# A change to a kernel

A Trainium2 kernel in raw Bass. Each change is traced through the code before it is run; then its result is given, and at the end why.

## The inputs

From the reference program:

~~~python
D_MODEL = 1024
BATCH = 1
SEQ = 512
DEPTH = 1
CHUNK = 64
QBLOCK = 128
SB_HEADS = 8
SB_HEAD_DIM = 64
SB_WIDTH = SB_HEADS * SB_HEAD_DIM
HG_HEADS = 8
HG_KDIM = 64
HG_VDIM = 64
HG_WIDTH = HG_HEADS * HG_KDIM
HG_VWIDTH = HG_HEADS * HG_VDIM
N_BRANCHES = 2
N_GROUPS = 4
EXPERTS_PER_GROUP = 4
N_EXPERTS = N_GROUPS * EXPERTS_PER_GROUP
TOP_K_INNER = 2
D_EXPERT = 512
IN_COLS = 3 * SB_WIDTH + 2 * HG_WIDTH + 2 * HG_VWIDTH + N_BRANCHES * D_MODEL
EPS = 1e-6
MEM_LEN = 256
RET_HEADS = 8
RET_DK = 64
RET_DV = 64
RET_CHUNK = 128
RET_WIDTH = RET_HEADS * RET_DV
RET_THETA_BASE = 10000.0
DIFF_HEADS = 4
DIFF_DQK = 64
DIFF_DV = 2 * DIFF_DQK
DIFF_WIDTH = DIFF_HEADS * DIFF_DV
Q_BLOCK = 128
MIX_WIDTH = RET_WIDTH + DIFF_WIDTH
RET_QK_COLS = RET_HEADS * RET_DK
DIFF_QK_COLS = DIFF_HEADS * 2 * DIFF_DQK
IN_SIZES = (RET_QK_COLS, RET_QK_COLS, RET_WIDTH, RET_WIDTH, DIFF_QK_COLS, DIFF_QK_COLS, DIFF_WIDTH)
XATTN_HEADS = 4
XATTN_DH = D_MODEL // XATTN_HEADS
def setup_inputs(seed=0):
    out = dict(first_inputs(seed))
    for name, value in second_inputs(seed + 1).items():
        if name != "x":
            out[name + "_2"] = value
    return out
def setup_inputs(seed=0):
    import zlib
    import numpy as np
    out = dict(_drawn_inputs(seed))
    spreads = {}
    factors = {'hg_norm_g': 3.816,
     'b_router_group': 3.286,
     'b_router_expert': 4.951,
     'diff_q_gain_2': 5.593,
     'diff_k_gain_2': 4.491,
     'diff_subln_2': 6.119,
     'group_scale_2': 4.301,
     'norm_x_2': 8.0,
     'norm_mem_2': 8.0,
     'xq_gain_2': 8.0,
     'xk_gain_2': 8.0,
     'norm_ffn_2': 13.956}
    for name, (base, spread) in spreads.items():
        noise = np.random.default_rng([zlib.crc32(name.encode()), seed]).standard_normal(out[name].shape)
        drawn = base * np.exp(spread * noise) if base else spread * noise
        out[name] = __import__('jax').numpy.asarray(drawn.astype(out[name].dtype))
    for name, factor in factors.items():
        out[name] = (out[name] * factor).astype(out[name].dtype)
    return out
~~~

## The kernel

This version passes the check below. Parts that the changes do not touch are left out, as marked.

~~~python
from contextlib import ExitStack
import itertools
import numpy as np
import concourse.bass as bass
from concourse import mybir
F32 = mybir.dt.float32
F32R = mybir.dt.float32r
I32 = mybir.dt.int32
U8 = mybir.dt.uint8
ALU = mybir.AluOpType
ACT = mybir.ActivationFunctionType
AX = mybir.AxisListType.X
P = 128
S_LEN = 512
D = 1024
NT = 4
KT = 8
NE = 16
CAP = 128
FT = 22
EPS = 1e-6
# ... lines 22 to 27 stand in the diff
HG_AT = 8
HG_EVERY = 2
HG_END = 2, 3, 3
HG_LEVEL = 1, 2, 1
HG_LAST = 1, 1, 1, 5
XA = 2, 3, 3, 4, 5, 4
XA_AT = 22
# ... lines 35 to 37 left out
RT_STEP = 2, 5, 20, 22, 23, 26, 28
DF = 3, 1, 3, 3, 2, 3, 3, 3, 7
TAIL = 4, 8, 12, 15
class Issued:
    def then_inc(self, *_):
        return self
class Counts:
    def __init__(self, sem):
        self.sem, self.known, self.now, self.n = sem, None, {}, {}
    def again(self):
        self.known, self.now, self.n = self.now, {}, {}
    def mark(self, name, *events, by=1):
        self.n[name] = self.n.get(name, 0) + by
        for e in events:
            assert e not in self.now, e
            self.now[e] = (name, self.n[name])
        return self.sem(name), by
    def at(self, event):
        if event is None or self.known is None:
            return None, 0
        name, value = self.known[event]
        return self.sem(name), value
    def newest(self, name):
        return self.sem(name), self.n.get(name, 0)
class Eng:
# ... lines 63 to 65 left out
    def wait_ge(self, sem, value):
        if self.e is not None and sem is not None and self.seen.get(sem.name, 0) < value:
            self.seen[sem.name] = value
            self.e.wait_ge(sem, value)
    def matmul(self, out, l, r, start, stop):
        return self.e.matmul(out, l, r, start=start, stop=stop) if self.e else Issued()
# ... lines 72 to 81 left out
    def ts(self, out, a, s1, s2, op0, op1=None):
        if not self.e:
            return Issued()
        if op1 is None:
            return self.e.tensor_scalar(out, a, s1, None, op0)
        return self.e.tensor_scalar(out, a, s1, s2, op0, op1)
# ... lines 88 to 103 left out
    def dma_start(self, out, in_):
        return self.e.dma_start(out, in_) if self.e else Issued()
# ... lines 106 to 125 left out
        for _ in gen:
# ... lines 127 to 138 left out
    def use(self, name):
        self.place[name] = len(self.uses)
        self.uses.append(name)
        return self.buf(name), self.old(name)
    def buf(self, use):
        return self.aps[self.place.get(use, 0) % len(self.aps)]
# ... lines 145 to 149 left out
        self.banks, self.groups = banks, groups
# ... lines 151 to 153 left out
        self.next, self.holder = {g: 0 for g in self.groups}, {}
    def use(self, group, name):
        of = self.groups[group]
        n = of[self.next[group] % len(of)]
        self.next[group] += 1
        old = self.holder.get(n)
        self.holder[n], self.place[name] = name, n
        return self.banks[n], None if old is None else ("free", old)
# ... lines 162 to 171 left out
        self.next, self.holder = dict(state[0]), dict(state[1])
# ... lines 173 to 188 left out
    for _ in range(n):
# ... lines 190 to 195 left out
    for _ in main:
# ... lines 197 to 200 left out
def drain(g):
    for _ in g:
        pass
def small_columns():
    at, where = 0, {}
# ... lines 206 to 212 left out
    at, where = 0, {}
# ... lines 214 to 219 left out
def const_arrays():
# ... lines 221 to 232 left out
    half = 32
# ... lines 234 to 246 left out
    masks = np.zeros((P, 8, P), np.float32)
# ... lines 248 to 256 left out
def _build(nc, t, ctx, force_dense):
    sems = {}
    def sem(name):
        if name not in sems:
            sems[name] = ctx.enter_context(nc.semaphore(name))
        return sems[name]
    counts = Counts(sem)
    at, mark, newest = counts.at, counts.mark, counts.newest
# ... lines 265 to 269 left out
    AH, AL = place("AH", 72, 16, F32R), place("AL", 88, 16, F32R)
# ... lines 271 to 279 left out
    def sb(name, cols, dt=F32):
# ... lines 281 to 286 left out
    cw, cn = const_columns()
    smalls = sb("smalls", sn)
    consts = sb("consts", cn)
    masks = sb("masks", 8 * P, U8)
# ... lines 291 to 296 left out
    psum = [ctx.enter_context(nc.psum_tensor(f"bank{i}", [P, 512], F32))[:, :] for i in range(8)]
    banks = Banks(psum, {"main": (0, 1, 2, 3), "zp": (4, 5), "tp": (6,), "op": (7,), "four": (0, 1, 2, 3), "three": (0, 1, 2), "row": (3,), "all": tuple(range(8))})
    rings = []
    def ring(aps, uses=()):
        rings.append(Ring(aps, uses))
        return rings[-1]
    def rest(kb, n):
        return REST[:, (kb - 104) * KB:(kb - 104 + n) * KB]
    def sc(name, j=None):
        a, n = sw[name]
        return smalls[:, a:a + n] if j is None else smalls[:, a + j:a + j + 1]
# ... lines 308 to 310 left out
    ident = cc("ident")
    st_at = [0]
    def stat(n):
        a = st_at[0]
        st_at[0] += n
        assert st_at[0] <= 3 * KB
        return st[:, a:a + n]
    def bc(ap, shape):
        return ap.to_broadcast(shape)
    def split(ap, n):
        w = ap.shape[1] // n
        return [ap[:, i * w:(i + 1) * w] for i in range(n)]
# ... lines 323 to 326 left out
    def cols(ap, j, n=P):
        return ap[:, j * n:(j + 1) * n]
# ... lines 329 to 331 left out
    slots, SEG, CH, WCH, gain_at = [], {}, [], [], {}
# ... lines 333 to 340 left out
    def plan_slot(i, src, nk, n, part):
        s = Slot()
        s.number, s.nk, s.n, s.part = len(slots), nk, n, part
        s.src = src
        s.ap, s.low = (x[i][:, 0:nk * n].rearrange("p (k n) -> p k n", k=nk) for x in (slot_mem, slot_low))
        taken[i] += 1
        s.i, s.landed, s.former, held[i] = i, 16 * taken[i], held[i], s
        slots.append(s)
        return s
    def plan_seg(name, w, n0, feat, n=512, nk=KT, k0=0, part=0, rows=4, turns=None, gain=None):
        SEG[name] = (len(CH), nk, n // P if feat else rows, feat)
# ... lines 352 to 358 stand in the diff
                CH.append((s, q))
    def plan_expert(w, nk):
        lines = w.rearrange("(p k) n -> p (k n)", k=nk)
        for half in range(2):
            src = lines[:, half * 2048:(half + 1) * 2048].rearrange("p (k n) -> p k n", k=4)
            s = plan_slot(expert_turns[sum(x.part == 1 for x in slots) % 8], src, 4, 512, 1)
# ... lines 365 to 373 stand in the diff
        plan_seg(f"bh{n}", t["w_branch_hg"][0], 512 * n, 1, nk=4)
    for n in range(2):
        plan_seg(f"wo{n}", t["w_out"][0], 512 * n, 0, turns=((4, 5), (7, 2))[n])
    xkv = t["xkv_2"][0]
    for n in range(2):
        plan_seg(f"xk{n}", xkv, 512 * n, 0, rows=2, turns=((0, 1), (6, 4))[n], gain=sc("nmem"))
# ... lines 380 to 386 left out
    moe_slots = [s for s in slots if s.part == 1]
    for n in range(2):
        plan_seg(f"xv{n}", xkv, 1024 + 512 * n, 0, part=2 + n, rows=2, gain=sc("nmem"), turns=((2, 0), (1, 3))[n])
    in_turn = itertools.cycle((1, 2, 0))
    for name, n0 in (("dq", 2048), ("dk", 2560), ("dv", 3072), ("rq", 0), ("rk", 512), ("rv", 1024), ("rg", 1536)):
        plan_seg(name, w_in2, n0, 0, part=3, gain=gains, turns=((2, 0), (1, 3))[name in ("dk", "rq", "rv")])
    for name, k in (("o2b", 4), ("o2a", 0)):
        for n in range(2):
            plan_seg(f"{name}{n}", t["w_out_2"][0], 512 * n, 0, nk=4, k0=k, part=3)
    for n in range(2):
        plan_seg(f"xq{n}", t["xq_2"][0], 512 * n, 0, part=3, gain=sc("nx"))
    for name, k in (("xoa", 0), ("xob", 4)):
        for n in range(2):
            plan_seg(f"{name}{n}", t["xo_2"][0], 512 * n, 0, nk=4, k0=k, part=3)
    for f in range(0, FT, 4):
        n = min(4, FT - f) * P
        plan_seg(f"fg{f}", t["w_gate_2"][0], f * P, 1, n=n, part=3, gain=sc("nffn"))
# ... lines 404 to 409 stand in the diff
    def high(c):
        return CHH[:, (c % 8) * 512:(c % 8) * 512 + CH[c][0].n]
    def low(c):
        s, q = CH[c]
        return s.low[:, q, :]
    def ends_slot(c):
        s, q = CH[c]
# ... lines 417 to 425 left out
    def steps_of(name, rows):
        _, nk, nj, _ = SEG[name]
# ... lines 428 to 433 left out
        return next(c for c in range(SEG["xk1"][0], SEG["xk1"][0] + KT) if c % 8 == place)
    def on_k(ap, k=KT):
        return ap.rearrange("p (k n) -> p k n", k=k)
    xd = t["x"][0].rearrange("(i p) d -> p i d", p=P)
    x3 = R1[:, :].rearrange("p (i d) -> p i d", i=NT)
    masks_f = rest(188, 4)
    hT = [on_k(x[:, :]) for x in (AH, AL)]
    q_sb, k_sb = by4(R2[:, 0:8 * KB]), by4(R2[:, 8 * KB:16 * KB])
    sig_s, sig_h = on_k(R1[:, :]), on_k(R2[:, :])
    q_hg, k_hg, cu, v_hg, g_hg = (four(120 + 8 * i) for i in range(5))
    y_hg = q_hg
    y_sb = [by4(x[:, :]) for x in (YH, YL)]
    y2 = [by4(x[:, :]) for x in (YH2, YL2)]
    v_sb = four(176)
    mhalf, ones = stat(8), stat(128)
    def norm_order(tag, nt, lag):
        out = []
        for n in range(nt + lag):
            out += [("sq", tag, n)] if n < nt else []
# ... lines 453 to 460 stand in the diff
    sbD = ring(split(rest(172, 4), 2), [("sbD", *x) for x in sb_items])
    lbw = stat(20)
    e0, e1, mx, lb, oml = (lbw[:, 4 * i:4 * i + 4] for i in range(5))
    EP = ring(split(rest(160, 4), 2), [("E", p, n) for p in range(4) for n in range(7)])
    KQ = ring(split(rest(164, 4), 2), [("K", p, n) for p in range(4) for n in range(7)])
    SCP = ring(split(rest(168, 8), 2), [("S", p) for p in range(4)])
    work = ring(split(rest(176, 8), 4) + split(rest(188, 4), 2),
                [(x, p) for p in range(4) for x in ("Q", "Kd", "Kt", "ST", "sq")])
    st_el, hg_ss = stat(16), stat(32)
    mgT = hT
# ... lines 471 to 473 left out
    scratch2, g2b = rest(124, 4), rest(120, 4)
# ... lines 475 to 527 left out
    fgb, lamb, lp = rest(168, 4), rest(192, 1), rest(193, 1)[:, 0:128]
# ... lines 529 to 568 left out
    def tensor(pe):
        def turn(tag, i, src, event, frees=None, by="pe_turned", group="main"):
            for half in range(2):
                b, old = banks.use(group, (tag, i, half))
                pe.wait_ge(*at(event))
                pe.wait_ge(*at(old))
                for k in range(4):
                    x = pe.transpose(cols(b, k), cols(src, 4 * half + k), ident)
                ev = [(tag, "t", i, half)]
                if half and frees:
                    ev.append(("free", frees))
                x.then_inc(*mark(by, *ev))
# ... lines 581 to 584 left out
        def seg(name, src, ready, way="", rows=False):
            c0, nk, nj, feat = SEG[name]
            bs = [banks.use("main", (way + name, j)) for j in range(nj)]
            for k, j in steps_of(name, rows):
                c = c0 + k
                hi, lo = high(c), low(c)
                b, old = bs[j]
                if k == 0:
                    pe.wait_ge(*at(old))
                pe.wait_ge(*at(ready(k, j)))
                pe.wait_ge(*at((way, "lo", c)))
                js = slice(j * P, (j + 1) * P)
                if feat:
                    l, r = (hi[:, js], lo[:, js]), [x[:, k, :] for x in src]
                else:
                    l, r = [x[:, k, js] for x in src], (hi, lo)
                pe.matmul(b[:, 0:r[0].shape[1]], l[0], r[0], k == 0, False)
                pe.matmul(b[:, 0:r[0].shape[1]], l[1], r[0], False, False)
                m = pe.matmul(b[:, 0:r[0].shape[1]], l[0], r[1], False, k == nk - 1)
                ev = []
                if k == nk - 1:
                    ev.append(("full", way + name, j))
                if j == nj - 1:
                    ev.append((way, "done", c))
                if ev:
                    m.then_inc(*mark("slot_free" if j == nj - 1 and ends_slot(c) else way + "pe_dense", *ev))
                yield
        def banks_for(group):
            banks.groups["main"] = banks.groups[group]
            return
            yield
        def rows_of(tag):
# ... lines 617 to 628 stand in the diff
            pe.wait_ge(*at(("q_sb", pr)))
            pe.wait_ge(*at(("k_sb", pr)))
            pe.wait_ge(*at(old))
            pe.matmul(z[:, 0:nk], q_sb[po:po + 64, pr, dg], k_sb[po:po + 64, pr, 0:nk], True, True).then_inc(
                *mark("pe_sb", ("sbz", h, i)))
            yield from pause(3 + SB[0] + SB[1])
# ... lines 635 to 638 left out
            for j in range(i + 1):
                x = pe.transpose(cols(b, j), cols(a, j), ident)
# ... lines 641 to 644 left out
            pe.wait_ge(*at(("v_sb", i)))
# ... lines 646 to 676 left out
        def hg_end(p):
# ... lines 678 to 688 left out
            pe.wait_ge(*at(("v_hg", 2)))
# ... lines 690 to 695 left out
            q, s, sp = work.buf(("Q", p)), work.buf(("ST", p)), SCP.buf(("S", p))
            pe.wait_ge(*at(("hgc", p, 7, 1)))
            pe.wait_ge(*at(("hgv", p)))
            pe.wait_ge(*at(("v_hg", 3)))
# ... lines 700 to 713 left out
            turn4(b, work.buf(("sq", p))).then_inc(*mark("pe_hg", ("hgy", p), ("free", ("sq", p))))
            yield
        hg_gen = staggered(hg_items(hg_begin, hg_level, hg_end), 4, HG_EVERY)
        gs1 = seg("gs1", hT, all_of("n1"))
        for _ in range(HG_AT):
# ... lines 719 to 776 left out
        for _ in pe.stepping(seg("wo1", mgT, lambda k, j: ("mg", k), rows=True)):
# ... lines 778 to 785 left out
        def k_turn(n, i):
# ... lines 787 to 789 left out
            turn4(b, kn[:, i, n * 512:(n + 1) * 512]).then_inc(*mark("pe_turned", ("kt", n, i)))
# ... lines 791 to 801 left out
        def seg_turned(name, src, ready, then, rows=False):
# ... lines 803 to 807 left out
        beside = {RT_STEP[0]: lambda: turn_row(3), RT_STEP[1]: lambda: logits(3), RT_STEP[2]: ranks,
# ... lines 809 to 811 left out
        for _ in pe.stepping(chain(seg_turned("xk0", mT, rows_of("nm"), lambda i: k_turn(0, i)), seg("xk1", mT, rows_of("nm")))):
# ... lines 813 to 818 left out
        def sparse():
            def times(bs, pairs, w0, n, events, between=None):
                for x in range(n):
# ... lines 822 to 824 left out
                    hi, lo = wide_high(w), wide_low(w)
# ... lines 826 to 922 left out
        for _ in pe.stepping(seg("xv1", mT, rows_of("nm"))):
# ... lines 924 to 927 left out
        def d_turn(x, i):
# ... lines 929 to 931 left out
            turn4(b, wp.buf(("wp", x, i))).then_inc(*mark("pe_turned", ("tp", x, i), ("free", ("wp", x, i))))
        drain(banks_for("three"))
        for x in ("dq", "dk"):
            drain(pe.stepping(seg_turned(x, h2, rows_of("n2"), lambda i, x=x: d_turn(x, i), rows=True)))
        def df_item(h, i):
# ... lines 937 to 965 left out
            pe.transpose(b[:, 0:P], wk.buf(("dn", h, i))[:, 0:P], ident).then_inc(
# ... lines 967 to 980 left out
        def rt_item(p):
# ... lines 982 to 997 left out
            for hh in range(2):
# ... lines 999 to 1005 left out
                m.then_inc(*mark("pe_rt", ("rs", p, hh)))
# ... lines 1007 to 1032 left out
        def q_turn(n, i):
# ... lines 1034 to 1036 left out
            turn4(b, wxs.buf(("wx", n, i))).then_inc(*mark("pe_turned", ("qt", n, i), ("free", ("wx", n, i))))
# ... lines 1038 to 1070 left out
        for _ in range(XA_AT):
            next(w3)
        interleave(w3, xa_gen)
        for i in range(NT):
            turn("n4", i, scratch5.buf(("cp", "n4", i)), ("n4", "c", i), ("cp", "n4", i))
# ... lines 1076 to 1081 left out
        banks.groups["main"] = (0, 1, 2, 3)
    def scalar(act):
        def own(x):
            x.then_inc(*mark("act_own"))
            act.wait_ge(*newest("act_own"))
        next_chunk = [0]
        def split_chunks(upto, way=""):
# ... lines 1089 to 1095 stand in the diff
                if c in gain_at:
                    act.wait_ge(*at("smalls"))
                    act.wait_ge(*at("gains") if s.part == 3 else (None, 0))
                    x = act.copy(high(c), raw(c), scale=gain_at[c])
                else:
                    x = act.copy(high(c), raw(c))
                x.then_inc(*mark(way + "act_hi", (way, "hi", c)))
                next_chunk[0] += 1
        def ahead(c, far):
            n = c
            while n < c + far and n + 1 < len(CH) and CH[n + 1][0].part == CH[c][0].part:
                n += 1
            return n
        def seg(name, evac=None, way="", rows=False, far=5):
            c0, nk, nj, _ = SEG[name]
            for k, j in steps_of(name, rows):
                if not rows and j == 0 or rows and j == nj - 1:
                    split_chunks(ahead(c0 + k, far), way)
                elif rows and j == 0:
                    split_chunks(min(ahead(c0 + k, far), c0 + 7), way)
                if evac and k == nk - 1:
                    evac(j)
                yield
        def evac_to(name, dst, at_, event, scale=1.0, after=None):
            def evac(j):
                act.wait_ge(*at(("full", name, j)))
                act.wait_ge(*at(after))
                act.copy(dst[:, at_ + j, :], banks.ap((name, j)), scale=scale).then_inc(
                    *mark("act_evac", (event, at_ + j), ("free", (name, j))))
            return evac
        def squares(tag, n, src, ring_, ss, event):
            b = ring_.buf(("sq", tag, n))
            act.wait_ge(*at(event))
            act.wait_ge(*at(ring_.old(("sq", tag, n))))
            act.activation(b, src, ACT.Square, accum=ss[:, n:n + 1]).then_inc(
                *mark("act_norm", (tag, "sq", n), ("free", ("sq", tag, n))))
        def hi_of(tag, i, half, dst):
            act.wait_ge(*at((tag, "t", i, half)))
            act.copy(dst[:, 4 * half:4 * half + 4, i * P:(i + 1) * P], by4(banks.ap((tag, i, half)))).then_inc(
                *mark("act_norm", (tag, "hi", i, half)))
        def norm_turn(of, ready, late=True):
            tag, nt, lag, rows, scratch, dst, ss, r = of
            waiting = []
            for n in range(nt + lag):
                if n < nt:
                    squares(tag, n, rows[n], scratch, ss, ready(n))
                if n >= lag:
                    i = n - lag
                    b = scratch.buf(("cp", tag, i))
                    act.wait_ge(*at((tag, "rs", i)))
                    act.wait_ge(*at(scratch.old(("cp", tag, i))))
                    act.copy(b, rows[i], scale=r[:, i:i + 1]).then_inc(*mark("act_norm", (tag, "c", i)))
                    waiting.append(i)
                    if len(waiting) > late:
                        k = waiting.pop(0)
                        for half in range(2):
                            hi_of(tag, k, half, dst[0])
            for k in waiting:
                for half in range(2):
                    hi_of(tag, k, half, dst[0])
        def head_squares(name, i, src, ring_):
            q = ring_.buf(("hn", name, i))
            act.wait_ge(*at((name, "c", i)))
# ... lines 1159 to 1177 stand in the diff
        def sb_item(h, i):
            nk = (i + 1) * P
            yield
            a, b = sbA.buf(("sbA", h, i))[:, 0:nk], sbB.buf(("sbB", h, i))[:, 0:nk]
            act.wait_ge(*at(("sbz", h, i)))
            act.wait_ge(*at(sbA.old(("sbA", h, i))))
# ... lines 1184 to 1195 left out
            if i == NT - 1:
                pr, po = h // 2, 64 * (h % 2)
                act.wait_ge(*at(("sbo", h, i)))
                act.copy(y_sb[0][po:po + 64, pr, :], psum[7][po:po + 64, :]).then_inc(*mark("act_sb", ("sbyh", h)))
        sb_gen = staggered([sb_item(h, i) for h, i in sb_items], SB[3], SB[4])
        def f_evac(f):
            act.wait_ge(*at(("full", "f_hg", f)))
            act.activation(cu[:, f, :], banks.ap(("f_hg", f)), ACT.Exp, scale=-1.0).then_inc(
# ... lines 1204 to 1212 left out
        for made, event, dst in (("qc", "qh", q_hg), ("gc", "gh", g_hg)):
            for i in range(4):
                act.wait_ge(*at((made, i)))
                act.activation(dst[:, i, :], dst[:, i, :], ACT.Silu).then_inc(*mark("act_hg", (event, i)))
# ... lines 1217 to 1229 left out
        def hg_end(p):
# ... lines 1231 to 1241 left out
            act.wait_ge(*at(work.old(("sq", p))))
            act.activation(work.buf(("sq", p)), banks.ap(("hgo", p)), ACT.Square).then_inc(*mark("act_hg", ("hgsq", p)))
            yield from pause(HG_LAST[p] + 2)
        hg_gen = staggered(hg_items(hg_begin, hg_level, hg_end), 4, HG_EVERY)
        gs1 = seg("gs1", evac_to("gs1", sig_s, 4, "gsc"))
        for _ in range(HG_AT):
# ... lines 1248 to 1256 left out
        def gates_on():
            while ends.n < 4:
                yield
            for first, made, event, dst in ((9, "gsc", "sigs", sig_s), (9 + KT, "ghc", "sigh", sig_h)):
                for f in range(KT):
                    def sig(made=made, event=event, dst=dst, f=f):
                        act.wait_ge(*at((made, f)))
                        act.activation(dst[:, f, :], dst[:, f, :], ACT.Sigmoid).then_inc(*mark("act_evac", (event, f)))
# ... lines 1265 to 1271 left out
        act.dma_start(g2b, t["ln2_row"].to_broadcast([P, D])).then_inc(*mark("d_g2", "g2b", by=16))
        act.dma_start(wr[:, :, 0:4], t["w_router_group"][0].rearrange("(k p) n -> p k n", p=P)).then_inc(*mark("d_wr", "wr", by=16))
        act.dma_start(wr[:, :, 4:20], t["w_router_expert"][0].rearrange("(k p) n -> p k n", p=P)).then_inc(*mark("d_wr2", "wr2", by=16))
        act.dma_start(bias[:, 0:4], t["b_router_group"].to_broadcast([P, 4])).then_inc(*mark("d_br", "br", by=16))
        act.dma_start(bias[:, 4:20], t["b_router_expert"].to_broadcast([P, 16])).then_inc(*mark("d_br2", "br2", by=16))
        def merged(half):
            def evac(j):
                f = 4 * half + j
                def hi():
                    act.wait_ge(*at(("mu", f)))
                    act.wait_ge(*at(("full", "gh1", 3)))
                    act.copy(mgT[0][:, f, :], sig_s[:, f, :]).then_inc(*mark("act_evac", ("mgh", f)))
                    if f == KT - 1:
                        act.wait_ge(*at(("full", "bh1", 3)))
                        act.dma_start(mem3, t["mem_2"][0].rearrange("(i p) d -> p i d", p=P)).then_inc(*mark("d_mem", "mem", by=16))
                        act.dma_start(x1, xd).then_inc(*mark("d_x2", "x again", by=16))
# ... lines 1288 to 1290 left out
        def keys_norm(n):
# ... lines 1292 to 1294 left out
            if n == 22:
                for i in range(2):
                    act.wait_ge(*at(("nm", "rs", i)))
                    act.wait_ge(*at(mscr.old(("cp", "nm", i))))
                    act.copy(mscr.buf(("cp", "nm", i)), mem3[:, i, :], scale=NM[7][:, i:i + 1]).then_inc(
                        *mark("act_norm", ("nm", "c", i)))
        n = 0
        for _ in act.stepping(seg("wo0")):
            n += 1
            keys_norm(n)
        def row_square(i):
            act.wait_ge(*at(("x1", i, 1)))
            act.wait_ge(*at(("rt", "sq", i - 1) if i else None))
# ... lines 1308 to 1313 left out
        def scaled_row(i):
            act.wait_ge(*at(("rt", "rs", i)))
            act.wait_ge(*at(("tn", i - 2) if i > 1 else None))
            act.copy(scaled[i % 2], x1[:, i, :], scale=rr[:, i:i + 1]).then_inc(*mark("act_norm", ("ts", i)))
        def store_row(i):
            act.wait_ge(*at(("tn", i)))
            act.dma_start(td3[:, i, :], tn[:, i, :]).then_inc(*mark(f"d_t{i}", ("td", i), by=16))
        n = 0
        for _ in act.stepping(seg("wo1", rows=True)):
# ... lines 1323 to 1352 left out
        beside = {2: last_row, 4: lambda: scaled_row(2), 8: lambda: scaled_row(3), 10: lambda: store_row(2),
# ... lines 1354 to 1356 left out
        for _ in act.stepping(chain(seg("xk0", keys_out, far=7),
                                    seg("xk1", far=7))):
# ... lines 1359 to 1481 left out
        for _ in act.stepping(seg("xv1", v_evac(1), far=3)):
# ... lines 1483 to 1538 left out
        def split_to(k, event, dst):
            act.wait_ge(*at(event))
            act.copy(dst, mixT[:, (k + 4) % 8, :]).then_inc(*mark("act_evac", ("mxh", k)))
# ... lines 1542 to 1562 left out
        def xa_item(h, i):
# ... lines 1564 to 1574 left out
            dst, at_ = (oT, 2 * h) if h < 2 else (halves(h2, 4), 2 * h - 4)
            for d in range(2):
# ... lines 1577 to 1579 left out
                act.copy(dst[0][:, at_ + d, :], banks.ap(("xo", h, d))).then_inc(*mark("act_xa", ("oTh", 2 * h + d)))
# ... lines 1581 to 1587 left out
        for _ in range(XA_AT):
# ... lines 1589 to 1606 left out
    def vector(dve):
# ... lines 1608 to 1611 left out
        def split_chunks(upto, way=""):
            while next_chunk[0] <= upto < len(CH) and CH[next_chunk[0]][0].part == CH[upto][0].part:
                c = next_chunk[0]
                dve.wait_ge(*at((way, "hi", c)))
                if c in gain_at:
                    dve.wait_ge(*at("smalls"))
                    x = dve.stt(low(c), raw(c), gain_at[c], high(c).bitcast(F32), ALU.mult, ALU.subtract)
                else:
                    x = dve.tt(low(c), raw(c), high(c).bitcast(F32), ALU.subtract)
                x.then_inc(*mark(way + "dve_lo", (way, "lo", c)))
                next_chunk[0] += 1
# ... lines 1623 to 1627 left out
        def seg(name, evac=None, way="", rows=False, far=5):
            c0, nk, nj, _ = SEG[name]
            for k, j in steps_of(name, rows):
                if not rows and j == 0 or rows and j == nj - 1:
                    split_chunks(ahead(c0 + k, far), way)
                elif rows and j == 0:
                    split_chunks(min(ahead(c0 + k, far), c0 + 7), way)
                if evac and k == nk - 1:
                    evac(j)
                yield
        def lo_of(tag, i, half, dst):
            at4 = slice(4 * half, 4 * half + 4), slice(i * P, (i + 1) * P)
            dve.wait_ge(*at((tag, "hi", i, half)))
            dve.tt(dst[1][:, at4[0], at4[1]], by4(banks.ap((tag, i, half))),
                   dst[0][:, at4[0], at4[1]].bitcast(F32), ALU.subtract).then_inc(
                *mark("dve_norm", (tag, "lo", i, half), ("free", (tag, i, half))))
        def norm_turn(of):
            for i in range(of[1]):
                for half in range(2):
                    lo_of(of[0], i, half, of[5])
        def head_norm(name, i, dst, ss, nh, w, ring_, after=None, by=None):
            if by:
                dve.wait_ge(*at(("full", name, i)))
                dve.wait_ge(*at(after))
                dve.wait_ge(*at(by[1]))
                dve.ts(dst, banks.ap((name, i)), by[0], None, ALU.mult).then_inc(
                    *mark("dve_evac", (name, "c", i), ("free", (name, i))))
            def sums():
                q = ring_.buf(("hn", name, i))
                dve.wait_ge(*at((name, "sq", i)))
                dve.reduce(ss, q[:, 0:512].rearrange("p (h v) -> p h v", v=w), ALU.add).then_inc(
                    *mark("dve_norm", (name, "sum", i), ("free", ("hn", name, i))))
                def scale():
                    d3 = dst.rearrange("p (h v) -> p h v", v=w)
                    dve.wait_ge(*at((name, "rs", i)))
                    dve.tt(d3, d3, ss.unsqueeze(2).to_broadcast([P, nh, w]), ALU.mult).then_inc(
                        *mark("dve_norm", (name, "n", i)))
                dve.postpone(PD[1], scale)
# ... lines 1666 to 1672 stand in the diff
        drain(seg("q_sb"))
        def k_evac(f):
            dve.wait_ge(*at(("full", "k_sb", f)))
# ... lines 1676 to 1682 stand in the diff
        dve.wait_ge(*at("lamb"))
        dve.tt(lp2, l4[:, 0:4:2, :], l4[:, 1:4:2, :], ALU.mult)
        own(dve.tt(mx, sc("lb0"), sc("lb1"), ALU.max))
        dve.reduce(lsum[:, 0:2], lp2, ALU.add).then_inc(*mark("dve_own", "lam_sum"))
        dve.tt(e0, sc("lb0"), mx, ALU.subtract)
        dve.tt(e1, sc("lb1"), mx, ALU.subtract).then_inc(*mark("dve_own", "lb_sub"))
        dve.wait_ge(*at("lb_exp"))
# ... lines 1690 to 1692 left out
        dve.ts(oml, lb, -1.0, 1.0, ALU.mult, ALU.add).then_inc(*mark("dve_own", "lb"))
# ... lines 1694 to 1696 left out
        dve.ts(lsum[:, 3:4], lsum[:, 2:3], -lam_init, None, ALU.add).then_inc(*mark("dve_norm", "nlam"))
        dve.stt(dgain, sc("gsc")[:, 4:8], 1.0 - lam_init, sc("subln").to_broadcast([P, 4]), ALU.mult, ALU.mult).then_inc(
            *mark("dve_norm", "dgain"))
        def sb_item(h, i):
# ... lines 1701 to 1709 left out
            dve.wait_ge(*at("ones"))
# ... lines 1711 to 1721 left out
        def f_evac(f):
            c = cu[:, f, :]
            def gate(n):
# ... lines 1725 to 1730 left out
                dve.ts(cols(k_hg[:, f, :], n), x, -1.0, 1.0, ALU.mult, ALU.add).then_inc(
# ... lines 1732 to 1745 left out
        def hg_level(p, n):
# ... lines 1747 to 1761 left out
            for hh in range(2):
                dst = by4(SCP.buf(("S", p))[:, hh * 512:(hh + 1) * 512])
# ... lines 1764 to 1766 left out
                dve.copy_predicated(dst, mk, by4(banks.ap(("hgs", p, n, hh)))).then_inc(
                    *mark("dve_hg", ("hgc", p, n, hh), ("free", ("hgs", p, n, hh))))
            yield
        def hg_end(p):
            Q, Kd, Kt, ST, sq = (work.buf((x, p)) for x in ("Q", "Kd", "Kt", "ST", "sq"))
# ... lines 1772 to 1801 left out
            dve.reduce(ss, sq.rearrange("p (a v) -> p a v", v=64), ALU.add).then_inc(*mark("dve_hg", ("hgr", p)))
# ... lines 1803 to 1808 left out
            dve.tt(by4(sq), by4(sq), g_hg[:, :, p * P:(p + 1) * P], ALU.mult).then_inc(*mark("dve_hg", ("hgn", p)))
            yield
            dve.wait_ge(*at(("hgy", p)))
            dve.ts(y_hg[:, p, :], banks.ap(("hgy", p)), sc("hgn", p), None, ALU.mult).then_inc(
# ... lines 1813 to 1815 left out
        gs1 = seg("gs1")
        for _ in range(HG_AT):
# ... lines 1818 to 1865 left out
        for _ in dve.stepping(seg("wo0", out_evac(0))):
# ... lines 1867 to 1874 left out
        for _ in dve.stepping(seg("wo1", out_evac(1), rows=True)):
# ... lines 1876 to 1994 left out
        beside = {3: last_row, 7: choose, 12: find_places, 16: find_flag, 17: find_rows, 20: lambda: ones_of(2),
# ... lines 1996 to 1998 left out
        for _ in dve.stepping(chain(seg("xk0", xk0_evac, far=7), seg("xk1", far=7))):
# ... lines 2000 to 2102 left out
        for _ in dve.stepping(seg("xv1", far=3)):
# ... lines 2104 to 2183 left out
        def split_to(k, dst):
            dve.wait_ge(*at(("mxh", k)))
            dve.tt(dst[1], mixT[:, (k + 4) % 8, :], dst[0].bitcast(F32), ALU.subtract).then_inc(*mark("dve_evac", ("mx", k)))
        def rt_item(p):
            yield from pause((RT[0] - 1) * p)
            kz, ST, sq = wkz.buf(("kz", p)), wst.buf(("rST", p)), wk_mem[p]
# ... lines 2190 to 2214 left out
            for hh in range(2):
                dve.wait_ge(*at(("rs", p, hh)))
                dve.wait_ge(*at(wkr.old(("rw", p, hh))))
                dve.stt(by4(wkr.buf(("rw", p, hh))), by4(banks.ap(("rs", p, hh))), cc("gneg")[:, 2 * p + hh:2 * p + hh + 1],
                        up, ALU.mult, ALU.mult).then_inc(*mark("dve_rt", ("rw", p, hh), ("free", ("rs", p, hh))))
# ... lines 2220 to 2222 left out
            dve.reduce(ss, sq.rearrange("p (a v) -> p a v", v=64), ALU.add).then_inc(*mark("dve_rt", ("rsum", p)))
# ... lines 2224 to 2226 left out
            dve.tt(sq.rearrange("p (a v) -> p a v", v=64), o.rearrange("p (a v) -> p a v", v=64),
                   ss.unsqueeze(2).to_broadcast([P, 8, 64]), ALU.mult).then_inc(*mark("dve_rt", ("rnn", p), ("free", ("ro", p))))
# ... lines 2229 to 2231 left out
            dve.tt(by4(sq), by4(sq), rg[:, :, p * P:(p + 1) * P], ALU.mult).then_inc(*mark("dve_rt", ("rn", p)))
            yield from pause(RT[4] + 1)
            dve.wait_ge(*at(("ry", p)))
            dve.ts(mixT[:, 4 + p, :], banks.ap(("ry", p)), sc("gsc", p), None, ALU.mult).then_inc(
# ... lines 2236 to 2251 left out
        drain(add_to_x("o2a", "x3", lambda i, n: ("x2b", i, n)))
# ... lines 2253 to 2269 left out
        def xa_item(h, i):
# ... lines 2271 to 2274 left out
            dve.ts(s[:, 1:2], s[:, 0:1], -0.0625, None, ALU.mult).then_inc(*mark("dve_xa", ("xm", h, i)))
# ... lines 2276 to 2280 left out
            dve.ts(w[:, 0:256], w[:, 0:256], s[:, 3:4], None, ALU.mult).then_inc(*mark("dve_xa", ("xp", h, i)))
# ... lines 2282 to 2292 left out
            dst, at_ = (oT, 2 * h) if h < 2 else (halves(h2, 4), 2 * h - 4)
# ... lines 2294 to 2302 left out
        for _ in range(XA_AT):
# ... lines 2304 to 2327 left out
    def gpsimd(pool):
        def rstd(r, ss, n, count, event, made, way=""):
            pool.wait_ge(*at(event))
            pool.ts(r, ss, 1.0 / count, EPS, ALU.mult, ALU.add).then_inc(*mark(way + "pool_own"))
            pool.wait_ge(*newest(way + "pool_own"))
            pool.tt(r, r, mhalf[:, 0:n], ALU.pow).then_inc(*mark(way + "pool_rstd", made))
        def head_rstd(name, i, ss, nh, w):
            pool.postpone(PD[0], lambda: rstd(ss, ss, nh, float(w), (name, "sum", i), (name, "rs", i)))
        def seg(name, evac=None, rows=False):
            nk = SEG[name][1]
            for k, j in steps_of(name, rows):
                if evac and k == nk - 1:
                    evac(j)
                yield
        def norm_rows(of):
            tag, nt, ss, r = of[0], of[1], of[6], of[7]
            for i in range(nt):
                rstd(r[:, i:i + 1], ss[:, i:i + 1], 1, 1024.0, (tag, "sq", i), (tag, "rs", i))
        pool.memset(mhalf, -0.5).then_inc(*mark("pool_own", "half"))
        pool.memset(ones, 1.0).then_inc(*mark("pool_own", "ones"))
# ... lines 2348 to 2354 stand in the diff
            if p < 2:
                pool.wait_ge(*at(("y_sb", 7)))
            pool.memset(SCP.buf(("S", p)), 0.0).then_inc(*mark("pool_hg", ("hgz", p)))
            yield
        def hg_level(p, n):
            if n < 7:
                w, h = LEVELS[n], LEVELS[n] // 2
# ... lines 2362 to 2396 left out
        pool.tensor_copy(token_no, ids_i[:, :].unsqueeze(2).to_broadcast([P, NT, 2])).then_inc(*mark("pool_own", "token_no"))
        pool.dma_start(tab[0:2048].rearrange("(s e) o -> s (e o)", e=NE), zer).then_inc(*mark("d_z", "tab0", by=16))
        norm_rows(NM)
        def gained_row(i):
            pool.wait_ge(*at("g2b"))
            pool.wait_ge(*at(("ts", i)))
# ... lines 2403 to 2410 left out
        def gather(e):
# ... lines 2412 to 2416 left out
            pool.gather(XG.buf(("xg", e)), tdram, rows).then_inc(*mark(f"d_xg{e % 2}", ("xg", e), by=16))
# ... lines 2418 to 2421 left out
        pool.wait_ge(*at(("nm", "lo", 1, 1)))
# ... lines 2423 to 2428 left out
        def sparse():
# ... lines 2430 to 2434 left out
            for i in range(NT):
                for c in range(2):
                    n = 2 * i + c
                    pool.scatter(tab, pos_i[:, n:n + 1], ids_i[:, i:i + 1]).then_inc(*mark(f"d_sc{n}", ("sc", n), by=16))
            for n in range(8):
                pool.wait_ge(*at(("sc", n)))
            pool.dma_start(idx_i[:, :], tab[0:2048].rearrange("(s e) o -> s (e o)", e=NE)).then_inc(*mark("d_idx", "idx", by=16))
# ... lines 2442 to 2446 left out
            for n in range(8):
                pool.gather(YB[n], odram, pos_i[:, n:n + 1]).then_inc(*mark(f"d_y{n}", ("yg", n), by=16))
        def dense():
# ... lines 2450 to 2452 left out
            for n in range(8):
                pool.memset(YB[n], 0.0).then_inc(sem(f"d_y{n}"), 16)
# ... lines 2455 to 2462 left out
        for _ in pool.stepping(seg("xv1")):
# ... lines 2464 to 2480 left out
        def rt_item(p):
# ... lines 2482 to 2488 left out
            rstd(rss[:, 8 * p:8 * p + 8], rss[:, 8 * p:8 * p + 8], 8, 64.0, ("rsum", p), ("rrs", p))
            yield
        drain(staggered([rt_item(p) for p in range(4)], 4))
        for i in range(NT):
            pool.postpone(2 + 4 * i, lambda i=i: rstd(rowx[:, i:i + 1], ssx[:, i:i + 1], 1, 1024.0, ("n3", "sq", i), ("rowx", i)))
        for n in range(2):
            drain(pool.stepping(seg(f"xq{n}", lambda i, n=n: head_rstd(
                f"xq{n}", i, qss[:, 8 * n + 2 * i:8 * n + 2 * i + 2], 2, 256), rows=True)))
# ... lines 2497 to 2517 stand in the diff
                sp.dma_start(od3[:, i, n * 512:(n + 1) * 512], xr[:, i, n * 512:(n + 1) * 512]).then_inc(
                    *mark(f"d_out{n}{i}", ("stored", i, n), by=16))
        for n in range(2):
            for i in range(NT):
                sp.wait_ge(*at(("stored", i, n)))
    def hg_items(begin, level, end):
# ... lines 2524 to 2529 left out
    def fork(eng, dense, sparse, again, *others):
# ... lines 2531 to 2545 left out
        for name in others:
            eng.wait_ge(sem("join_" + name), 1)
# ... lines 2548 to 2558 left out
    def _(e):
        tensor(Eng(e))
    @block.scalar
    def _(e):
        scalar(Eng(e))
    @block.vector
    def _(e):
        vector(Eng(e))
    @block.gpsimd
    def _(e):
        gpsimd(Eng(e))
    @block.sync
    def _(e):
# ... lines 2572 to 2575 left out
def layout(inputs):
# ... lines 2577 to 2591 left out
    c, m, _ = const_arrays()
# ... lines 2593 to 2607 left out
~~~

## The check

Each version is built for the chip and then run in the instruction-level simulator with its race detector on. The run must end, and the outputs must be finite and agree with the reference within bounds. A version can fail by a data race, a semaphore race, a deadlock, NaN or inf, wrong values, a read of memory that it has not written, or a refusal by the build. The simulator fills memory that was never written with NaN and refuses most reads of bytes that still belong to an earlier tile.

## Change 1, to the kernel above

~~~diff
--- before.py
+++ after.py
@@ -22,6 +22,8 @@
 NEG = -1.0e30
 KB = 256
 LEVELS = (128, 64, 32, 16, 8, 4, 2)
+FIRST_TURN = 4, 14, 20
+WARM = 10
 PD = 4, 5, 4, 4
 SB = 3, 5, 3, 6, 4
 GATE = 5
@@ -352,7 +354,7 @@
         for k in range(0, nk, 4):
             m = min(4, nk - k)
             src = w[(k0 + k) * P:(k0 + k + m) * P, n0:n0 + n].rearrange("(k p) n -> p k n", p=P)
-            s = plan_slot(turns[k // 4] if turns else next(in_turn) if part == 3 else len(slots) % 3, src, m, n, part)
+            s = plan_slot(turns[k // 4] if turns else next(in_turn), src, m, n, part)
             for q in range(s.nk):
                 if gain is not None:
                     gain_at[len(CH)] = gain[:, k + q:k + q + 1]
@@ -365,9 +367,12 @@
             WCH.append((s, 0))
             WCH.append((s, 2))
     w_in, w_in2 = t["w_in"][0], t["w_in_2"][0]
-    for n, (name, feat) in enumerate((("q_sb", 1), ("k_sb", 1), ("v_sb", 0), ("q_hg", 1), ("f_hg", 1), ("v_hg", 0),
-                                      ("g_hg", 0), ("gs0", 1), ("gs1", 1), ("gh0", 1), ("gh1", 1))):
-        plan_seg(name, w_in, 512 * n, feat, gain=sc("ln1"))
+    first_turns = {"v_sb": (0, 1), "q_sb": (2, 5), "k_sb": (0, 1)}
+    in_turn = itertools.cycle((2, 0, 1))
+    for n, (name, feat) in zip((2, 0, 1, *range(3, 11)), (
+            ("v_sb", 0), ("q_sb", 1), ("k_sb", 1), ("q_hg", 1), ("f_hg", 1), ("v_hg", 0), ("g_hg", 0),
+            ("gs0", 1), ("gs1", 1), ("gh0", 1), ("gh1", 1))):
+        plan_seg(name, w_in, 512 * n, feat, gain=sc("ln1"), turns=first_turns.get(name))
     for n in range(2):
         plan_seg(f"bs{n}", t["w_branch_sb"][0], 512 * n, 1, nk=4)
     for n in range(2):
@@ -404,6 +409,9 @@
         plan_seg(f"fu{f}", t["w_up_2"][0], f * P, 1, n=n, part=3, gain=sc("nffn"))
     for n in range(2):
         plan_seg(f"wd{n}", t["w_down_2"][0], 512 * n, 0, nk=FT, part=3)
+    def landed(c):
+        s, q = CH[c]
+        return (sem("w_first"), 16) if s.number == 0 and q < 2 else (sem(f"w_land{s.i}"), s.landed)
     def raw(c):
         s, q = CH[c]
         return s.ap[:, q, :]
@@ -453,8 +461,9 @@
             out += [("cp", tag, n - lag)] if n >= lag else []
         return out
     rows2 = [(i, half) for i in range(NT) for half in range(2)]
-    scratch1 = ring(split(rest(128, 24), 6), norm_order("n1", NT, 1))
-    N1 = ("n1", NT, 1, [x3[:, i, :] for i in range(NT)], scratch1, hT, stat(NT), stat(NT))
+    scratch1 = ring(split(rest(128, 24), 6), [("sq", "n1", i) for i in range(NT)] + [("cp", "n1", i) for i in range(2, NT)])
+    ss0, r0 = stat(NT), stat(NT)
+    diag = split(rest(160, 1), 2)
     sb_items = [(h, i) for h in range(8) for i in range(NT)]
     sbA = ring(split(rest(160, 6), 3), [("sbA", *x) for x in sb_items])
     sbB = ring(split(rest(166, 6), 3), [("sbB", *x) for x in sb_items])
@@ -617,12 +626,30 @@
             return lambda k, j: (tag, "lo", j, 1)
         def all_of(tag, nt=NT):
             return lambda k, j: (tag, "lo", nt - 1, 1)
+        def turn_scaled(i):
+            for half in range(2):
+                b, old = banks.use("zp", ("n1", i, half))
+                pe.wait_ge(*at(("x", i)))
+                pe.wait_ge(*at(("n1", "c", i)))
+                pe.wait_ge(*at(old))
+                for k in range(4):
+                    m = pe.matmul(cols(b, k), cols(x3[:, i, :], 4 * half + k), diag[i], True, True)
+                m.then_inc(*mark("pe_turned", ("n1", "t", i, half)))
+        def turn_first(i):
+            turn("n1", i, scratch1.buf(("cp", "n1", i)), ("n1", "c", i), ("cp", "n1", i), group="zp")
+        pe.wait_ge(*at("ones"))
+        for _ in range(WARM):
+            pe.matmul(psum[7][:, 0:P], ones, ones, True, True)
         pe.wait_ge(*at("ident"))
-        for i in range(NT):
-            turn("n1", i, scratch1.buf(("cp", "n1", i)), ("n1", "c", i), ("cp", "n1", i))
+        turn_scaled(0)
+        beside = dict(zip(FIRST_TURN, (lambda: turn_scaled(1), lambda: turn_first(2), lambda: turn_first(3))))
+        n = 0
+        for _ in seg("v_sb", hT, lambda k, j: ("n1", "lo", j, k // 4), rows=True):
+            n += 1
+            if n in beside:
+                beside[n]()
         drain(seg("q_sb", hT, all_of("n1")))
         drain(seg("k_sb", hT, all_of("n1")))
-        drain(seg("v_sb", hT, rows_of("n1")))
         def sb_item(h, i):
             pr, po, nk, dg = h // 2, 64 * (h % 2), (i + 1) * P, slice(i * P, (i + 1) * P)
             z, old = banks.use("zp", ("z", h, i))
@@ -1089,7 +1116,7 @@
             while next_chunk[0] <= upto < len(CH) and CH[next_chunk[0]][0].part == CH[upto][0].part:
                 c = next_chunk[0]
                 s = CH[c][0]
-                act.wait_ge(sem(f"w_land{s.i}"), s.landed)
+                act.wait_ge(*landed(c))
                 act.wait_ge(*at(done_before(c, way)))
                 if way == "sp_":
                     act.wait_ge(*at(("wdone", len(WCH) - 4 + c % 8 // 2)))
@@ -1159,19 +1186,31 @@
             act.wait_ge(*at(ring_.old(("hn", name, i))))
             act.activation(q[:, 0:512], src, ACT.Square).then_inc(*mark("act_norm", (name, "sq", i)))
         act.dma_start(smalls[:, :], t["smalls"]).then_inc(*mark("d_s", "smalls", by=16))
-        act.dma_start(x3[:, 0, :], xd[:, 0, :]).then_inc(*mark("d_x0", ("x", 0), by=16))
         act.dma_start(ident, t["consts"][:, 0:P]).then_inc(*mark("d_id", "ident", by=16))
-        for i in range(1, NT):
-            act.dma_start(x3[:, i, :], xd[:, i, :]).then_inc(*mark(f"d_x{i}", ("x", i), by=16))
-        act.dma_start(consts[:, P:cn], t["consts"][:, P:cn]).then_inc(*mark("d_c", "consts", by=16))
-        act.dma_start(masks_f, t["masks"]).then_inc(*mark("d_m", "masks_f", by=16))
-        act.dma_start(lamb, t["diff_lambda_2"].to_broadcast([P, 256])).then_inc(*mark("d_lam", "lamb", by=16))
-        norm_turn(N1, lambda i: ("x", i))
+        if act.e:
+            act.e.preload_act_table_set("natural_log_exp_and_others")
+        v0 = SEG["v_sb"][0]
+        squares("n1", 0, x3[:, 0, :], scratch1, ss0, ("x", 0))
+        squares("n1", 1, x3[:, 1, :], scratch1, ss0, ("x", 1))
+        split_chunks(v0)
+        hi_of("n1", 0, 0, hT[0])
+        split_chunks(v0 + 1)
+        hi_of("n1", 0, 1, hT[0])
+        split_chunks(v0 + 3)
+        hi_of("n1", 1, 0, hT[0])
+        split_chunks(v0 + 7)
+        hi_of("n1", 1, 1, hT[0])
+        squares("n1", 2, x3[:, 2, :], scratch1, ss0, ("x", 2))
+        squares("n1", 3, x3[:, 3, :], scratch1, ss0, ("x", 3))
+        n = 0
+        for _ in seg("v_sb", evac_to("v_sb", v_sb, 0, "v_sb"), rows=True):
+            n += 1
+            for i in (2, 3):
+                if n == FIRST_TURN[i - 1] + 1:
+                    for half in range(2):
+                        hi_of("n1", i, half, hT[0])
         drain(seg("q_sb", evac_to("q_sb", q_sb, 0, "q_sb", 0.125)))
         drain(seg("k_sb"))
-        drain(seg("v_sb", evac_to("v_sb", v_sb, 0, "v_sb")))
-        if act.e:
-            act.e.preload_act_table_set("natural_log_exp_and_others")
         act.wait_ge(*at("lb_sub"))
         act.activation(lbw[:, 0:8], lbw[:, 0:8], ACT.Exp).then_inc(*mark("act_evac", "lb_exp"))
         act.activation(lsum[:, 0:2], lsum[:, 0:2], ACT.Exp).then_inc(*mark("act_evac", "lam_exp"))
@@ -1666,7 +1705,22 @@
             dve.postpone(PD[0], sums)
         dve.wait_ge(*at("smalls"))
         dve.tt(gains, sc("fin"), sc("nmix"), ALU.mult).then_inc(*mark("dve_own", "gains"))
-        norm_turn(N1)
+        v0 = SEG["v_sb"][0]
+        split_chunks(v0)
+        lo_of("n1", 0, 0, hT)
+        split_chunks(v0 + 1)
+        lo_of("n1", 0, 1, hT)
+        split_chunks(v0 + 3)
+        lo_of("n1", 1, 0, hT)
+        split_chunks(v0 + 7)
+        lo_of("n1", 1, 1, hT)
+        n = 0
+        for _ in seg("v_sb", rows=True):
+            n += 1
+            for i in (2, 3):
+                if n == FIRST_TURN[i - 1] + 1:
+                    for half in range(2):
+                        lo_of("n1", i, half, hT)
         dve.wait_ge(*at("consts"))
         dve.wait_ge(*at("masks_f"))
         dve.tensor_copy(masks[:, :], masks_f).then_inc(*mark("dve_norm", "masks"))
@@ -1676,7 +1730,6 @@
             dve.tensor_copy(k_sb[:, f, :], banks.ap(("k_sb", f))).then_inc(
                 *mark("dve_evac", ("k_sb", f), ("free", ("k_sb", f))))
         drain(seg("k_sb", k_evac))
-        drain(seg("v_sb"))
         l4 = lamb.rearrange("p (a d) -> p a d", a=4)
         lp2 = lp.rearrange("p (a d) -> p a d", a=2)
         dve.wait_ge(*at("smalls"))
@@ -2348,7 +2401,15 @@
         pool.memset(seg01, 1.0).then_inc(*mark("pool_own"))
         pool.wait_ge(*newest("pool_own"))
         pool.memset(seg01[:, 0:512:128], 0.0).then_inc(*mark("pool_own", "seg01"))
-        norm_rows(N1)
+        for i in range(NT):
+            rstd(r0[:, i:i + 1], ss0[:, i:i + 1], 1, 1024.0, ("n1", "sq", i), ("n1", "rs", i))
+            pool.wait_ge(*at(("n1", "rs", i)))
+            if i < 2:
+                pool.wait_ge(*at("ident"))
+                dst, src = diag[i], ident
+            else:
+                dst, src = scratch1.buf(("cp", "n1", i)), x3[:, i, :]
+            pool.ts(dst, src, r0[:, i:i + 1], None, ALU.mult).then_inc(*mark("pool_norm", ("n1", "c", i)))
         ends = Steps()
         def hg_begin(p):
             pool.wait_ge(*at(SCP.old(("S", p))))
@@ -2497,21 +2558,35 @@
         pool.flush()
         norm_rows(N4)
     def sync(sp):
+        def load_rows(i):
+            sp.dma_start(x3[:, i, :], xd[:, i, :]).then_inc(*mark(f"d_x{i}", ("x", i), by=16))
+        load_rows(0)
+        load_rows(1)
+        late = {4, 5, 6, 7}
         for s in slots:
             if s.former is not None:
                 sp.wait_ge(sem("slot_free"), s.former.number + 1)
-            elif s.i in (4, 5, 6, 7):
+            if s.i in late and s.number > 3:
+                late.remove(s.i)
                 sp.wait_ge(*at(("y2", 3)))
                 if s.i == 6:
                     sp.wait_ge(*at("x again"))
-            elif s.i == 3:
+            elif s.i == 3 and s.former is None:
                 for i in range(2, NT):
                     sp.wait_ge(*at(("td", i)))
                 sp.wait_ge(*at(("x", "t", 0, 1)))
-            if s.number < 3:
-                for i in range(NT):
-                    sp.wait_ge(*at(("x", i)))
-            sp.dma_start(s.ap, s.src).then_inc(sem(f"w_land{s.i}"), 16)
+            if s.number == 0:
+                sp.dma_start(s.ap[:, 0:2, :], s.src[:, 0:2, :]).then_inc(sem("w_first"), 16)
+                sp.dma_start(s.ap[:, 2:4, :], s.src[:, 2:4, :]).then_inc(sem(f"w_land{s.i}"), 16)
+            else:
+                sp.dma_start(s.ap, s.src).then_inc(sem(f"w_land{s.i}"), 16)
+            if s.number == 1:
+                load_rows(2)
+                load_rows(3)
+            if s.number == 3:
+                sp.dma_start(consts[:, P:cn], t["consts"][:, P:cn]).then_inc(*mark("d_c", "consts", by=16))
+                sp.dma_start(masks_f, t["masks"]).then_inc(*mark("d_m", "masks_f", by=16))
+                sp.dma_start(lamb, t["diff_lambda_2"].to_broadcast([P, 256])).then_inc(*mark("d_lam", "lamb", by=16))
         for n in range(2):
             for i in range(NT):
                 sp.wait_ge(*at(("out", i, n)))
~~~

### Trace

1. The hunks in order.
 - Constants `FIRST_TURN = 4, 14, 20` and `WARM = 10`.
 - `plan_seg` draws unspecified slots from `in_turn`.
 - Planning order becomes v_sb, q_sb, k_sb, with turns (0,1), (2,5), (0,1), then cycle (2,0,1).
 - `landed(c)` adds semaphore `w_first`.
 - `scratch1` gets six uses, `N1` is replaced by `ss0, r0`, and `diag` sits at rest(160,1).
 - PE: warm matmuls into `psum[7]`, `turn_scaled`/`turn_first` on "zp" (banks 4, 5), v_sb by rows first.
 - ScalarE: DMAs removed, table preload moved up, chunk splits mixed with `hi_of`.
 - VectorE: the same mix with `lo_of`.
 - GpSimd: scales into `diag` or scratch, on `pool_norm`.
 - SP: x loads, split slot 0, consts, masks_f and lamb, the `late` set.

2. Slot plan by hand. v_sb takes numbers 0 (i=0) and 1 (i=1); q_sb 2 (i=2) and 3 (i=5); k_sb 4 (i=0) and 5 (i=1); q_hg 6 (i=2) and 7 (i=0); the next is 8 (i=1). Eleven segments end at number 21. bs and bh take 22 to 25 in slots 0, 1, 2, 0; wo0 takes 26 and 27 in slots 4 and 5. SP waits `slot_free >= s.former.number + 1`: number 4 waits for 1, number 6 for 3, number 7 for 5. PE consumes v_sb, q_sb, k_sb, q_hg, which is planning order, so the k-th increment is the k-th slot. The counts agree. The later `in_turn = itertools.cycle((1, 2, 0))` rebinds the same name before the part 3 segments that draw from it.

3. Does dropping the `elif` let slot 5 be reused too early later? Number 27 has i=5 and former number 3, so SP waits for 4. Then `if s.i in late and s.number > 3` is now a separate `if`, so it also waits for `("y2", 3)`. Slots 4, 6 and 7 hit it at first use, and slot 6 still waits "x again". Slot 3 is guarded by `s.former is None`. Closed.

4. Is slot 5 free memory at the start? Its address and that of its low half are in left-out lines. Printed early buffers are x3, hT, scratch1 at 128–152, diag at 160, v_sb at 176–184, masks_f at 188 and lamb at 192. Nothing printed places slot 5 on any of them, so no fault can be drawn here, but it stays the main unknown.

5. `w_first`: number 0 issues two DMAs. Columns 0:2 add 16 to `w_first`, and 2:4 add 16 to `w_land0`. Chunks 0 and 1 wait `w_first` 16, chunks 2 and 3 wait `w_land0` 16; number 4 then waits 32. Each semaphore has one DMA in flight per value: number 4 is only issued after `slot_free` 1, which follows the use of chunks 0–3. The Trainium skill says the full 16 means all data landed. Sound.

6. PE start. `ones` is memset by GpSimd and awaited before the ten matmuls, [128,128] into bank 7, fp32 operands. Bank 7's next writer is PE itself, and the skill page on PSUM says matmuls complete in program order, so that reuse is ordered. `turn_scaled(i)`: the stationary operand is x3[:, i, 128 features] and the moving operand is `diag[i]` = ident·r, giving out[feature, token] = x·r. That is the scaled transpose wanted. rest(160,1) is 256 floats, so two 128-wide matrices fit exactly. The writer of `diag` is `pool.ts(dst, src, r0...)` after `at("ident")` and the rs self-wait; PE waits `("n1", "c", i)` and `("x", i)`. Four start/stop matmuls in one bank use disjoint columns and each is a whole group, so a cleared bit harms nothing.

7. Banks. `turn_scaled(0)` takes 4 and 5, old None. `turn_scaled(1)` waits `("free", ("n1", 0, half))`, given by `lo_of`, which itself waits the hi copy. So ScalarE, VectorE and PE are serial on each bank. v_sb uses main banks 0–3; q_sb reuses them after `("free", ("v_sb", j))` from `evac_to`. No collision.

8. Is there a cycle among the engines? The printed row-mode calls (cap at `c0 + 7` for j == 0, freeing at j == nj-1) fit row-major steps: j=0 is steps 1–8, j=3 is 25–32; `steps_of` itself is left out. ScalarE: squares 0 and 1, chunk 0, hi(0,0), chunk 1, hi(0,1), chunks 2–3, hi(1,0). VectorE has the same order with lo. PE steps 1–4 need lo chunks 0–3 and lo(0,0); all precede lo(1,0). After step 4 PE runs `turn_scaled(1)`, needing banks freed by lo(0,·) and `diag[1]` from square 1, already issued. hi(1,0) then follows, with chunks 4–7 landed in slot 1 before hi(1,1). No cycle.

9. Middle and last trips. At step 14 PE runs `turn_first(2)`, which needs c 2 from square 2, issued before ScalarE's loop. ScalarE and VectorE take it at n = 15; v_sb j=2 starts at step 17. Row 3 turns after step 20, is copied at 21, and is needed at 25. ScalarE's evacuation of j=0 at step 8 waits a matmul PE reaches without it. At step 28 `ahead(3, 5)` is 8, which overwrites the high place of chunk 0 and needs done 0 from PE step 25; at step 32, chunk 12 needs done 4 from step 29. Both precede and depend on nothing later.

10. Scratch and x3. scratch1 places are sq0–3 at 0–3, cp2 at 4, cp3 at 5, so nothing is reused. GpSimd reads x3 rows 2 and 3 after `("n1", "sq", i)`, which ScalarE issued after `("x", i)`. The diag bytes are next written by sbA, after ScalarE waited `("n1","t",...)` and "sbz". cu over sq2 and sq3 is ScalarE's own output again, written after it waited `("n1","t",...)`, which follows GpSimd's wait on `("n1","sq",i)`; cp2 and cp3 are read by PE before v_hg is produced. Ordered.

11. Removed waits. SP no longer waits all x rows before slots; that was only pacing, since every consumer waits `("x", i)` itself or, like GpSimd, waits for the square issued behind that wait. `norm_turn(N1)` and `norm_rows(N1)` are all replaced. The earlier table preload sits before Square and Copy; later HG code already runs Square after that preload. q_sb still waits `all_of("n1")`.

12. Weighing: no step gave a fault. The riskiest new access is the early DMA into slot 5, whose address is not printed; its reuse is closed by `sp.wait_ge(sem("slot_free"), s.former.number + 1)` plus the y2 wait. The most intricate new order, hi/lo against PE turns, closes with the `("free", ...)` events. The forecast is a pass.

Verdict before the run: it passes the check (chance of passing: 77 in 100).

### Result

The version deadlocked.

~~~text
DeadlockException: Deadlock detected!
simulate(): machine quiescent with 72 timeline(s) still parked — deadlock:
  core 0 I-10423: parked on SemWait { wait: SyncWait { sync_type: semaphore, id: 140, ant_name: Some("d_x2"), wait_mode: sem_ge_imm, wait_value: Some(32), wait_reg: None }, receive_overhead_ns: 8 }
  core 0 I-13253: parked on SemWait { wait: SyncWait { sync_type: semaphore, id: 127, ant_name: Some("act_norm"), wait_mode: sem_ge_imm, wait_value: Some(9), wait_reg: None }, receive_overhead_ns: 7 }
[cut]
~~~

## Trying a fix

The list is cut; of two printed waits, the first is `d_x2` at 32. `Counts.mark` numbers a semaphore in the order the functions are traced, so the running order must match. ScalarE's `"x again"` also uses `d_x2`. The change moved `("x", 2)` into `sync`, traced likely after `scalar`, so `"x again"` became 16 and `("x", 2)` 32. SP's load brings only 16; ScalarE parks in `squares("n1", 2, ...)` and never reaches its later `"x again"` load. Counting `act_norm`: two squares, four `hi_of`, two squares, so 9 is `("n1", "hi", 2, 0)`, VectorE's wait. The line at fault is `load_rows`' mark. One semaphore must not span two tracing functions: giving `"x again"` its own name fixes both counts and keeps the loads on SP. No other moved name is shared in print.

~~~diff
--- before.py
+++ after.py
@@ -1324,5 +1324,5 @@
                         act.wait_ge(*at(("full", "bh1", 3)))
                         act.dma_start(mem3, t["mem_2"][0].rearrange("(i p) d -> p i d", p=P)).then_inc(*mark("d_mem", "mem", by=16))
-                        act.dma_start(x1, xd).then_inc(*mark("d_x2", "x again", by=16))
+                        act.dma_start(x1, xd).then_inc(*mark("d_again", "x again", by=16))
                 act.postpone(3 + 2 * j, hi)
             return evac
~~~

With `d_again`, `("x", 2)` is 16 on `d_x2` and `"x again"` is 16 on its own semaphore, whatever the tracing order. ScalarE gets past its square, GpSimd scales row 2 and VectorE's wait for 9 can be met. The patch costs one more semaphore, whose total is not printed. The early use of slot 5, and code after the first turns, may still hide a fault that this deadlock covered. A pass is the likelier outcome. Chance of passing: 80 in 100.

The patched version passed the check.

The pass confirms that the shared count on `d_x2` held the run up, and no second fault showed in the simulator; the patched version was not run on a chip. It cures the fault and gives up only one more semaphore. The mark in `load_rows` could be renamed instead. "One semaphore must not span two tracing functions" is too strong: it may, where the increments are sure to arrive in the order in which their marks are traced. The tracing order was guessed; the value 32 bears it out.

## Why change 1 failed

The deciding rule comes from the code: `self.n[name] = self.n.get(name, 0) + by` gives each event its value when `mark` is called, so a name holds only while its marks are traced in the order in which their increments arrive. Before the change both marks stood in `scalar`, row load first, and that kept them right. A chip would hang as well, since the wait is unsatisfiable; not run.

The trace in hindsight. Step 11 went wrong: "every consumer waits `("x", i)` itself" was taken as closure, without asking which value that event resolves to. Step 3 repeated "x again" without looking at its `mark`, and step 8's "No cycle" followed dependencies by event name only; step 9's "issued before ScalarE's loop" leaned on the same assumption.

A search for `d_x` in the failing version shows `mark("d_x2", "x again", by=16)` in `scalar` and `mark(f"d_x{i}", ("x", i), by=16)` in `sync`. With `Counts.mark` and the printed order of the engine bodies, the value for row 2 could be forecast before any run, provided the counting pass, which is left out, takes the bodies in that order.

The swap has a second effect that the trace missed: slot 6's `sp.wait_ge(*at("x again"))` would wait for 16, which the row load alone meets. The run stops before that, and the patched version does not have it. The slot numbers, banks and `w_first` counts of steps 2, 5 and 7 recount correctly.

To carry over. When an instruction that increments a semaphore moves, to another engine's program or within one, and the builder numbers increments in call order, look up every other `mark` on that semaphore name, recompute the value each wait gets, and check that the increments arrive in that order.
